# A change to a kernel

A Trainium2 kernel in Tile for eight cores. Each change is traced through the code before it is run; then its result is given, and at the end why.

## The inputs

From the reference program:

~~~python
D_MODEL = 1024
BATCH = 1
SEQ = 512
DEPTH = 1
DEC_BATCH = 1
DEC_SEQ = 2048
PAST_LEN = 128
MIX_WIDTH = D_MODEL
FOURIER_WIDTH = D_MODEL // 2
N_FOURIER_GROUPS = 4
FOURIER_GROUP = FOURIER_WIDTH // N_FOURIER_GROUPS
HEAD_DIM = 64
N_HEADS = (MIX_WIDTH - FOURIER_WIDTH) // HEAD_DIM
N_KV_HEADS = 2
Q_PER_KV = N_HEADS // N_KV_HEADS
ATTN_WIDTH = N_HEADS * HEAD_DIM
KV_WIDTH = N_KV_HEADS * HEAD_DIM
IN_WIDTH = FOURIER_WIDTH + ATTN_WIDTH + 2 * KV_WIDTH
WINDOW = 128
BLOCK = 128
D_FF = 4 * D_MODEL
LN_EPS = 1e-5
DEEPNORM_ALPHA = (2.0 * DEPTH) ** 0.25
DEEPNORM_BETA = (8.0 * DEPTH) ** -0.25
NEG_BIG = -1e30
kernel_name = 'hymba_fnet_swa_alibi_deepnorm_encoder'
_drawn_inputs = setup_float32
def setup_float32(seed: int = 0) -> dict:
    key = jax.random.key(0)
    ks = jax.random.split(key, 16)
    f32 = jnp.float32
    nrm = lambda k, shape, s: jax.random.normal(k, shape, f32) * s
    return {
        'x_prompt': nrm(ks[0], (BATCH, SEQ, D_MODEL), 1.0),
        'x_sample': nrm(ks[1], (DEC_BATCH, DEC_SEQ, D_MODEL), 1.0),
        'ln_emb_g': 1.0 + nrm(ks[2], (D_MODEL,), 0.02),
        'ln_emb_b': nrm(ks[3], (D_MODEL,), 0.02),
        'w_in': nrm(ks[4], (DEPTH, D_MODEL, IN_WIDTH), D_MODEL ** -0.5),
        'w_fourier': nrm(ks[5], (DEPTH, N_FOURIER_GROUPS, FOURIER_GROUP, FOURIER_GROUP), FOURIER_GROUP ** -0.5),
        'sink_logits': nrm(ks[6], (DEPTH, N_HEADS), 0.5),
        'w_out': nrm(ks[7], (DEPTH, MIX_WIDTH, D_MODEL), DEEPNORM_BETA * MIX_WIDTH ** -0.5),
        'ln_mix_g': 1.0 + nrm(ks[8], (DEPTH, D_MODEL), 0.02),
        'ln_mix_b': nrm(ks[9], (DEPTH, D_MODEL), 0.02),
        'w_ff1': nrm(ks[10], (DEPTH, D_MODEL, D_FF), D_MODEL ** -0.5),
        'w_ff2': nrm(ks[11], (DEPTH, D_FF, D_MODEL), DEEPNORM_BETA * D_FF ** -0.5),
        'ln_ffn_g': 1.0 + nrm(ks[12], (DEPTH, D_MODEL), 0.02),
        'ln_ffn_b': nrm(ks[13], (DEPTH, D_MODEL), 0.02),
    }
def setup_float32(seed=0):
    import zlib
    import numpy as np
    out = dict(_drawn_inputs(seed))
    spreads = {}
    factors = {'ln_emb_b': 2.796,
     'sink_logits': 8.0,
     'ln_mix_g': 7.653,
     'ln_mix_b': 7.287,
     'ln_ffn_g': 8.284,
     'ln_ffn_b': 7.924}
    for name, (base, spread) in spreads.items():
        noise = np.random.default_rng([zlib.crc32(name.encode()), seed]).standard_normal(out[name].shape)
        drawn = base * np.exp(spread * noise) if base else spread * noise
        out[name] = __import__('jax').numpy.asarray(drawn.astype(out[name].dtype))
    for name, factor in factors.items():
        out[name] = (out[name] * factor).astype(out[name].dtype)
    return out
def setup_inputs():
    return {k: jnp.asarray(v).astype(jnp.bfloat16) for k, v in setup_float32(0).items()}
~~~

## The kernel

This version passes the check below. Parts that the changes do not touch are left out, as marked.

~~~python
import ml_dtypes
import numpy as np
import concourse.bass as bass
import concourse.tile as tile
from concourse import mybir
from concourse.expressions import smax, smin
from concourse.libnrt import (
    PhysicalAddress,
    get_dma_mask_from_physical,
    logical_to_physical_core_id,
)
BF = mybir.dt.bfloat16
F32 = mybir.dt.float32
ALU = mybir.AluOpType
ACTF = mybir.ActivationFunctionType
AX = mybir.AxisListType
GROUPS = [list(range(8))]
ALPHA = 2.0 ** 0.25
# ... lines 19 to 22 left out
    return {
        "x_sample": (None, CORES, None),
        "x_prompt": (None, CORES, None),
    }
def _tables():
    bf = ml_dtypes.bfloat16
    c = np.arange(128)
    ang = 2 * np.pi * np.outer(c, c) / 128
    C, S = np.cos(ang), np.sin(ang)
    chan = np.zeros((8, 128, 2, 2, 128))
    for r in range(8):
        a, b = r >> 2, (r >> 1) & 1
        phi = (-1.0) ** a * (1j ** b)
        chan[r, :, 0, 0], chan[r, :, 0, 1] = C, S
        chan[r, :, 1, 0] = phi.real * C - phi.imag * S
        chan[r, :, 1, 1] = phi.real * S + phi.imag * C
    seq = np.zeros((2, 128, 2, 2, 4, 512))
    seqp = np.zeros((2, 64, 2, 4, 256))
    for sh in range(2):
        for kk in range(2):
            s = 4 * np.arange(512) + 2 * kk + sh
            for j in range(4):
                th = 2 * np.pi * (np.outer(128 * j + np.arange(128), s) % 2048) / 2048
                seq[sh, :, kk, 0, j] = np.cos(th) / 512
                seq[sh, :, kk, 1, j] = -np.sin(th) / 512
        s = 2 * np.arange(256) + sh
        for j in range(4):
            th = 2 * np.pi * (np.outer(64 * j + np.arange(64), s) % 512) / 512 - (np.pi / 2) * (j >> 1) * sh
            seqp[sh, :, 0, j] = np.cos(th) / 256
            seqp[sh, :, 1, j] = -np.sin(th) / 256
    dist = np.zeros((8, 2, 64, 5, 320))
    for r in range(8):
        for s in range(5):
            if s < 4:
                q = 256 * r + 64 * s + np.arange(64)
                k = 256 * r + 64 * (s - 2) + np.arange(320)
                n = 2048
            else:
                q = 64 * r + np.arange(64)
                k = 64 * min(max(r - 2, 0), 3) + np.arange(320)
                n = 512
            rel = np.abs(k[None, :] - q[:, None])
            ok = (rel <= 128) & (k >= 0)[None, :] & (k < n)[None, :]
            dist[r, :, :, s] = np.where(ok, -rel, MASK)
    diag = np.zeros((128, 5, 128))
    diag[:, 0] = np.eye(128)
    isl = np.zeros((128, 4))
    for i in range(4):
        slope = np.repeat([2.0 ** -(i + 1), 2.0 ** -(i + 5)], 64)
        diag[:, 1 + i] = np.diag(slope)
        isl[:, i] = 1.0 / slope
    tabs = [np.ascontiguousarray(t.astype(np.float32).astype(bf)) for t in
            (chan.reshape(8, 128, 512), seq.reshape(2, 128, 8192), seqp.reshape(2, 64, 2048),
             dist.reshape(8, 128, 1600), diag.reshape(128, 640), isl)]
    pair = 0.5 * (np.arange(128)[:, None] % 64 == np.arange(128)[None, :] % 64)
    return tabs + [np.ascontiguousarray(pair.astype(np.float32))]
def kernel(tc, ins, outs):
    nc = tc.nc
    chan_d, seq_d, seqp_d, dist_d, diag_d, isl_d, pair_d = [
        nc.inline_tensor(t, name=f"tab{i}") for i, t in enumerate(_tables())]
    pid_sp = nc.sync.partition_id()
    pid_v = nc.vector.partition_id()
    prev_v = nc.vector.snap(smax(pid_v, 1) - 1)
    next_v = nc.vector.snap(smin(pid_v + 1, 7))
    win_v = nc.vector.snap(smin(smax(pid_v, 2) - 2, 3))
    sh_sp = nc.sync.snap(pid_sp % 2)
    def load(out, in_):
        return nc.sync.dma_start(out=out, in_=in_)
    def bcast(v, n, p=128):
        return bass.AP(tensor=v.tensor, offset=v.offset, ap=[[0, p], [1, n]])
    xs, xp = ins["x_sample"][0], ins["x_prompt"][0]
    w_in, w_out, w_f = ins["w_in"][0], ins["w_out"][0], ins["w_fourier"][0]
    w_ff1, w_ff2 = ins["w_ff1"][0], ins["w_ff2"][0]
    def vec(name):
        v = ins[name]
        return v[:] if len(v.shape) == 1 else v[0]
    NT = [128, 128, 64]
    NC = [1024, 1024, 512]
    COL = [0, 128, 256]
    per = tc.alloc_tile_pool(name="per", bufs=1)
# ... lines 103 to 109 stand in the diff
        return psum.tile(shape, dt, name=name, tag="b1", bufs=4)
    x0 = [per.tile([128, NC[t]], BF, name=f"x0_{t}") for t in range(3)]
    x1 = [per.tile([128, NC[t]], BF, name=f"x1_{t}") for t in range(3)]
    def vec_tiles(nm, tag):
        return (per.tile([128, 2, 1024], BF, name=f"v{nm}", tag=f"v{tag}"),
                per.tile([128, 2, 512], BF, name=f"w{nm}", tag=f"w{tag}"))
    def load_vec(tiles, nm):
        for i, gb in enumerate("gb"):
            v = vec(f"ln_{nm}_{gb}")
            load(tiles[0][:, i, :], bcast(v, 1024))
            for c in range(2):
                load(tiles[1][64 * c:64 * c + 64, i, :], bcast(v[512 * c:512 * c + 512], 512, 64))
    vec_e = vec_tiles("e", "e")
    vec_m = vec_tiles("m", "m")
    diag = per.tile([128, 5, 128], BF, name="diag")
    pair = per.tile([128, 128], F32, name="pair")
    gbr = per.tile([32, 128], BF, name="gbr")
    gbT = per.tile([128, 32], F32, name="gbT")
    epst = per.tile([128, 1], F32, name="epst")
# ... lines 129 to 134 stand in the diff
        return early.tile(shape, dt, name=name, tag=tag or name, **kw)
    xin = et([128, 2560], "xin")
    x0T = et([128, 8, 320], "x0T")
    win = et([128, 8, 1280], "win")
    chan = et([128, 2, 2, 128], "chan")
    wf = et([128, 4, 128], "wf")
    seq = et([128, 2, 2, 4, 512], "seq")
    seqp = et([64, 2, 4, 256], "seqp")
    dist = et([128, 5, 320], "dist")
# ... lines 144 to 155 stand in the diff
    xv = [xin[:, 0:1024], xin[:, 1024:2048], xin[:, 2048:2560]]
    load(xv[0], xs[0:128, :])
    load(xv[1], xs[128:256, :])
    for c in range(2):
        load(xv[2][64 * c:64 * c + 64, :], xp[:, 512 * c:512 * c + 512])
    load(diag[:].rearrange("p a b -> p (a b)"), diag_d[:, :])
    for i, nm in enumerate(["ln_emb_g", "ln_emb_b", "ln_mix_g", "ln_mix_b"]):
        load(gbr[8 * i:8 * i + 8, :], vec(nm).rearrange("(k p) -> k p", p=128))
# ... lines 164 to 228 stand in the diff
        for k in range(8):
            if t < 2:
                nc.tensor.matmul(p[:], x0T[:, k, COL[t]:COL[t] + 128], win[:, k, 1152:1280],
                                 start=(k == 0), stop=(k == 7))
            else:
                for c in range(2):
                    nc.tensor.matmul(p[64 * c:64 * c + 64], x0T[:, k, 256:320], win[:, k, 1152:1280],
                                     start=(k == 0), stop=(k == 7))
        c0 = [256, 384, 576][t]
        nc.scalar.copy(kvm[:, c0:c0 + 128], p[:])
    def proj(c0):
        p = ps1([128, 320], F32, "pj")
        for k in range(8):
            nc.tensor.matmul(p[:], win[:, k, c0:c0 + 128], x0T[:, k, :], start=(k == 0), stop=(k == 7))
        return p
# ... lines 244 to 266 stand in the diff
        (nc.vector.tensor_copy if g % 2 else nc.scalar.copy)(uT[:, g, :], p[:])
    zs = et([128, 8, 2, 256], "zs", tag="P0")
    zp = et([64, 8, 256], "zp", tag="P1")
    for t in range(3):
        n = NT[t]
        for sh in range(2):
            p = ps2("pab")
            for g in range(4):
                nc.tensor.matmul(p[0:n, g // 2, 256 * (g % 2):256 * (g % 2) + 256],
                                 uT[:, g, COL[t]:COL[t] + n],
                                 mb[:, sh, g].rearrange("p a d -> p (a d)"),
                                 start=(g % 2 == 0), stop=True, skip_group_check=True)
            src = p[0:n].rearrange("p a (b f) -> p (a b) f", b=2)
            if t < 2:
                dst = zs[:].rearrange("p (g h) j f -> p g h j f", h=2)[:, :, sh, t, :]
# ... lines 282 to 313 stand in the diff
            for a in range(2):
                c0 = 512 + 256 * a + 64 * i
                nc.tensor.matmul(p[64 * a:64 * a + 64], win[:, k, c0:c0 + 64], x0T[:, k, :],
                                 start=(k == 0), stop=(k == 7))
        pv = p[:].rearrange("p (s q) -> p s q", s=5)
        nc.scalar.activation(qbd[0:64, i, :, 0:64], pv[0:64], ACTF.Copy, scale=0.125)
        nc.vector.tensor_scalar(qbd[64:128, i, :, 64:128], pv[64:128], 0.125, None, ALU.mult)
    nc.vector.tensor_tensor(skc[:], sinkb[:], isl[:], ALU.mult)
    KW = et([128, 4, 128], "KW")
    VW = et([128, 4, 128], "VW")
    KP = et([128, 5, 64], "KP")
    nc.vector.tensor_copy(KW[:, 1:3, :].rearrange("p a b -> p (a b)"), kvm[:, 0:256])
    nc.vector.tensor_copy(KW[:, 0:1, :], KV[:, bass.ds(prev_v, 1), 128:256])
    nc.vector.tensor_copy(KW[:, 3:4, :], KV[:, bass.ds(next_v, 1), 0:128])
    nc.vector.tensor_copy(VW[:, 1:3, :].rearrange("p a b -> p (a b)"), kvm[:, 256:512])
    nc.vector.tensor_copy(VW[:, 0:1, :], KV[:, bass.ds(prev_v, 1), 384:512])
    nc.vector.tensor_copy(VW[:, 3:4, :], KV[:, bass.ds(next_v, 1), 256:384])
    nc.vector.tensor_copy(KP[:], KV[:, bass.ds(win_v, 5), 512:576])
    nc.vector.tensor_copy(VP[0:64, :, :], KV[0:64, bass.ds(win_v, 5), 576:704][:, 0:5:2, :])
    nc.vector.tensor_copy(VP[64:128, 0:2, :], KV[64:128, bass.ds(win_v, 5), 576:704][:, 1:5:2, :])
    KWf = KW[:].rearrange("p a b -> p (a b)")
    KPf = KP[:].rearrange("p a b -> p (a b)")
    Pb = [et([128, 4, 448], f"Pb{i}", tag=f"P{i}") for i in range(2)]
# ... lines 337 to 349 stand in the diff
            i = 2 * h + u
            nc.tensor.matmul(p[:, u, 1:321], diag[:, 1 + i, :], dist[:, s, :], start=True, stop=False,
                             skip_group_check=True)
# ... lines 353 to 358 stand in the diff
        for u in range(2):
            i = 2 * h + u
            nc.scalar.activation(Pb[odd][:, i, d0:d0 + 321], p[:, u, rng], ACTF.Exp, bias=ngm[:, i:i + 1],
                                 accum_out=sm[:, i:i + 1])
    def T(s, h):
        odd = s % 2
        tp = ps1([128, 2, 3, 128], BF, "ptp")
        for u in range(2):
            for b in range(3):
                c0 = 128 * b + (0 if odd else 64)
# ... lines 369 to 374 stand in the diff
        for u in range(2):
            for b in range(3):
                vv = VW[:, s // 2 + b, :] if s < 4 else VP[:, b, :]
                nc.tensor.matmul(po[s][:, 2 * h + u, :], PT[s, h][:, u, b, :], vv,
                                 start=(b == 0), stop=(b == 2), skip_group_check=True)
# ... lines 380 to 402 stand in the diff
        Xf = X[:].rearrange("p r j f -> p (r j) f")
        nc.vector.tensor_tensor(V[:], Xf[:, 0:8, :], Xf[:, 8:16, :], ALU.add)
        nc.vector.tensor_tensor(Y[:, 0], V[:, 0:4], V[:, 4:8], ALU.add)
        nc.vector.tensor_tensor(Y[:, 1], V[:, 0:4], V[:, 4:8], ALU.subtract)
        nc.vector.tensor_tensor(YP[:], XP[:, 0:4], XP[:, 4:8], ALU.add)
    def F2(kk):
        if kk < 2:
            p = ps1([128, 512], F32, "pf")
            for j in range(4):
                for ab in range(2):
                    nc.tensor.matmul(p[:], Y[:, kk, j, 128 * ab:128 * ab + 128], seq[:, kk, ab, j, :],
                                     start=(j == 0 and ab == 0), stop=(j == 3 and ab == 1))
            nc.scalar.copy(os_[:, :, :, :, kk], p[:].rearrange("p (s j m) -> p s j m", s=8, j=2))
        else:
            p = ps1([128, 256], F32, "pfp")
            for j in range(4):
                for ab in range(2):
# ... lines 420 to 456 stand in the diff
            for c in range(2):
# ... lines 458 to 470 stand in the diff
    for c in range(1, 4):
        load_ff1(c)
    ff2 = late.tile([128, 32, 1024], BF, name="ff2")
    hT = per.tile([128, 32, 320], BF, name="hT", tag="wo")
    vec_f = vec_tiles("f", "e")
    load_vec(vec_f, "ffn")
    f2v = w_ff2.rearrange("(k p) f -> p k f", p=128)
    for q in range(16):
        load(ff2[:, 2 * q:2 * q + 2, :], f2v[:, 2 * q:2 * q + 2, :])
    def ffn1(f, lo, hi):
        p = ps1([128, hi - lo], F32, "pff")
        for k in range(8):
            nc.tensor.matmul(p[:], ff1[f // 8][:, k, 128 * (f % 8):128 * (f % 8) + 128], x1T[:, k, lo:hi],
                             start=(k == 0), stop=(k == 7))
# ... lines 485 to 499 stand in the diff
        for arm in tc.SwitchCoreId([mybir.EngineType.Pool], n=512):
            rank = arm.logical % 8
            base = arm.logical - rank
            me = arm.pa.phys
            phys = [logical_to_physical_core_id(base + k, arm.node_id_4 & 1, trn_type="TRN2") for k in range(8)]
            if rank:
                pa = PhysicalAddress.from_phys(phys[0])
                cc.remote_dma(recv[:, rank - 1], y, remote_sem=sem, pid=pa.pnc, routing_id=pa.rid,
                              dma_engine_mask=get_dma_mask_from_physical(me, phys[0]))
            else:
                cc.wait_entry_barrier(synchronizes=[recv[:]])
# ... lines 511 to 563 stand in the diff
    per.release()
~~~

## The check

Each version is built for the chip and then run in the instruction-level simulator with its race detector on. The run must end, and the outputs must be finite and agree with the reference within bounds. A version can fail by a data race, a semaphore race, a deadlock, NaN or inf, wrong values, a read of memory that it has not written, or a refusal by the build. The simulator fills memory that was never written with NaN and refuses most reads of bytes that still belong to an earlier tile. Tile gives a tile its slot at its first write; tiles of one tag take their slots in the order in which the code first writes them, while other ready work may be reordered; a deadlock over slots is found when the kernel is built.

## Change 1, to the kernel above

~~~diff
--- before.py
+++ after.py
@@ -103,7 +103,7 @@
     small = tc.alloc_tile_pool(name="small", bufs=2)
     psum = tc.alloc_tile_pool(name="psum", bufs=1, space=bass.MemoryType.PSUM)
     def rtile(t):
-        return small.tile([128, NC[t]], F32, name="r", tag="r" if t < 2 else "rp", bufs=2 if t < 2 else 1)
+        return small.tile([128, NC[t]], F32, name="r", tag="r" if t < 2 else "rp", bufs=2)
     def ps2(name):
         return psum.tile([128, 2, 512], F32, name=name, tag="b2", bufs=2)
     def ps1(shape, dt, name):
@@ -129,6 +129,9 @@
     x1T = per.tile([128, 8, 320], BF, name="x1T")
     wo = per.tile([128, 8, 1024], BF, name="wo", tag="wo")
     ff1 = [per.tile([128, 8, 1024], BF, name="ff10", tag="ff10")]
+    order = tc.manual_schedule(engines={mybir.EngineType.PE, mybir.EngineType.Activation, mybir.EngineType.DVE,
+                                        mybir.EngineType.SP, mybir.EngineType.Pool})
+    order.__enter__()
     early = tc.alloc_tile_pool(name="early", bufs=1)
     def et(shape, name, dt=BF, tag=None, bufs=None):
         kw = {} if bufs is None else {"bufs": bufs}
@@ -144,12 +147,19 @@
     isl = et([128, 4], "isl")
     sinkb = et([128, 4], "sinkb")
     skc = et([128, 4], "skc")
-    warm = et([128, 512], "warm", tag="KV")
+    warm = et([128, 512], "warm", tag="ha")
     qbd = et([128, 4, 5, 128], "qbd")
     VP = et([128, 3, 128], "VP")
+    KV = et([128, 8, 704], "KV")
+    X = et([128, 8, 2, 256], "X")
+    XP = et([64, 8, 256], "XP")
+    hf = et([128, 2, 8, 64], "hf")
+    hfp = et([128, 8, 32], "hfp")
+    cc_ctx = tc.collective(replica_groups=GROUPS, shared_outs=[KV[:], X[:], XP[:], hf[:], hfp[:]], sems=3)
+    cc = cc_ctx.__enter__()
     nc.vector.memset(warm[:], 0.0)
     nc.vector.memset(epst[:], EPS)
-    nc.gpsimd.memset(qbd[:], 0.0)
+    nc.gpsimd.memset(qbd[:].bitcast(mybir.dt.uint32), 0)
     nc.gpsimd.memset(VP[64:128, 2, :], 0.0)
     dummy = small.tile([128, 1], F32, name="dummy")
     nc.scalar.activation(dummy[:], epst[:], ACTF.Sqrt)
@@ -164,65 +174,88 @@
     load(pair[:], pair_d[:, :])
     wv = w_in.rearrange("(k p) f -> p k f", p=128)
     load(win[:, :, 1024:1280], wv[:, :, 1024:1280])
+    load(win[:, :, 0:256], wv[:, :, 0:256])
     load(chan[:].rearrange("p a b c -> p (a b c)"), chan_d[bass.ds(pid_sp, 1)].rearrange("o p f -> p (o f)"))
     load(wf[:], w_f.rearrange("g c d -> c g d"))
-    load(win[:, :, 0:256], wv[:, :, 0:256])
     load(win[:, :, 256:512], wv[:, :, 256:512])
-    for _ in range(8):
+    load(isl[:], isl_d[:, :])
+    for a in range(2):
+        load(sinkb[64 * a:64 * a + 64, :], bcast(ins["sink_logits"][0][4 * a:4 * a + 4], 4, 64))
+    load(win[:, :, 512:768], wv[:, :, 512:768])
+    load(win[:, :, 768:1024], wv[:, :, 768:1024])
+    for _ in range(10):
         p = ps1([128, 512], F32, "pwarm")
         nc.tensor.matmul(p[:], warm[:, 0:128], warm[:], start=True, stop=True)
-    def stats(src, t, ncol):
+    def stats(src, ncol):
         nch = ncol // 512
         st = small.tile([128, nch, 6], F32, name="st", tag=f"st{nch}")
         for c in range(nch):
             nc.vector.bn_stats(st[:, c, :], src[:, 512 * c:512 * c + 512])
         return st
-    def finish_stats(st, paired):
+    def aggr(st):
         mv = small.tile([128, 2], F32, name="mv")
-        rs = small.tile([128, 1], F32, name="rs")
         nc.vector.bn_aggr(mv[:], st[:].rearrange("p a b -> p (a b)"))
-        if paired:
-            pp = ps1([128, 2], F32, "pstat")
-            nc.tensor.matmul(pp[:], pair[:], mv[:], start=True, stop=True)
-            mu = small.tile([128, 2], F32, name="mu")
-            nc.vector.tensor_copy(mu[:], pp[:])
-            d = small.tile([128, 1], F32, name="dl")
-            nc.vector.tensor_tensor(d[:], mv[:, 0:1], mu[:, 0:1], ALU.subtract)
-            nc.vector.scalar_tensor_tensor(mv[:, 1:2], d[:], d[:], mu[:, 1:2], ALU.mult, ALU.add)
-            mv = [mu[:, 0:1], mv[:, 1:2]]
-        else:
-            mv = [mv[:, 0:1], mv[:, 1:2]]
-        nc.scalar.activation(rs[:], mv[1], ACTF.Sqrt, bias=epst[:])
+        return mv
+    def combine(mv):
+        pp = ps1([128, 2], F32, "pstat")
+        nc.tensor.matmul(pp[:], pair[:], mv[:], start=True, stop=True)
+        mu = small.tile([128, 2], F32, name="mu")
+        nc.vector.tensor_copy(mu[:], pp[:])
+        d = small.tile([128, 1], F32, name="dl")
+        nc.vector.tensor_tensor(d[:], mv[:, 0:1], mu[:, 0:1], ALU.subtract)
+        nc.vector.scalar_tensor_tensor(mv[:, 1:2], d[:], d[:], mu[:, 1:2], ALU.mult, ALU.add)
+        return mu[:, 0:1], mv[:, 1:2]
+    def std(var, scale=1.0):
+        rs = small.tile([128, 1], F32, name="rs", bufs=4)
+        nc.scalar.activation(rs[:], var, ACTF.Sqrt, bias=epst[:], scale=scale)
+        return rs
+    def normalize(out, src, mu, rs):
         nc.vector.reciprocal(rs[:], rs[:])
-        return mv[0], rs[:]
-    def normalize(out, src, mu, rs):
-        nc.vector.tensor_scalar(out, src, mu, rs, ALU.subtract, ALU.mult)
-    def transpose_scaled(src, t, dst, base):
+        nc.vector.tensor_scalar(out, src, mu, rs[:], ALU.subtract, ALU.mult)
+    def transposes(src, t):
         nb = NC[t] // 128
         tp = ps1([128, nb, 128], BF, "tp")
         for b in range(nb):
             nc.tensor.transpose(tp[:, b, :], src[:, 128 * b:128 * b + 128], diag[:, 0, :])
+        return tp
+    def evac_scaled(tp, t, dst, base, on_dve):
         for k in range(8):
             g, bb = gbT[:, base + k:base + k + 1], gbT[:, base + 8 + k:base + 9 + k]
             o = dst[:, k, COL[t]:COL[t] + NT[t]]
             i = tp[:, k, :] if t < 2 else tp[:, k % 4, 64 * (k // 4):64 * (k // 4) + 64]
-            if k % 2:
+            if k in on_dve:
+                nc.vector.tensor_scalar(o, i, g, bb, ALU.mult, ALU.add)
+            else:
                 nc.scalar.activation(o, i, ACTF.Identity, bias=bb, scale=g)
-            else:
-                nc.vector.tensor_scalar(o, i, g, bb, ALU.mult, ALU.add)
     def affine_pool(x, t, vt):
         v = vt[0] if t < 2 else vt[1]
         nc.gpsimd.tensor_tensor(x[:], x[:], v[:, 0, :], ALU.mult)
         nc.gpsimd.tensor_tensor(x[:], x[:], v[:, 1, :], ALU.add)
-    for t in range(3):
-        st = stats(xv[t], t, NC[t])
-        mu, rs = finish_stats(st, t == 2)
-        normalize(x0[t][:], xv[t], mu, rs)
-        if t == 0:
-            pg = ps1([128, 32], BF, "pg")
-            nc.tensor.transpose(pg[:], gbr[:], diag[0:32, 0, 0:32])
-            nc.scalar.copy(gbT[:], pg[:])
-        transpose_scaled(x0[t], t, x0T, 0)
+    junk = small.tile([128, 1024], BF, name="junk", tag="y")
+    s1 = small.tile([128, 2], F32, name="s1")
+    nc.scalar.activation(junk[:], xv[1], ACTF.Identity, scale=1.0 / 1024, accum_out=s1[:, 0:1])
+    mv0 = aggr(stats(xv[0], 1024))
+    stp = stats(xv[2], 512)
+    rs0 = std(mv0[:, 1:2])
+    nc.scalar.activation(junk[:], xv[1], ACTF.Square, scale=1.0 / 32, accum_out=s1[:, 1:2])
+    normalize(x0[0][:], xv[0], mv0[:, 0:1], rs0)
+    mvp = aggr(stp)
+    pg = ps1([128, 32], BF, "pg")
+    nc.tensor.transpose(pg[:], gbr[:], diag[0:32, 0, 0:32])
+    nc.scalar.copy(gbT[:], pg[:])
+    nv1 = small.tile([128, 1], F32, name="nv1")
+    nc.vector.scalar_tensor_tensor(nv1[:], s1[:, 0:1], s1[:, 0:1], s1[:, 1:2], ALU.mult, ALU.subtract)
+    rs1 = std(nv1[:], -1.0)
+    tp0 = transposes(x0[0], 0)
+    mup, varp = combine(mvp)
+    rsp = std(varp)
+    normalize(x0[1][:], xv[1], s1[:, 0:1], rs1)
+    tp1 = transposes(x0[1], 1)
+    evac_scaled(tp0, 0, x0T, 0, (0, 2, 4, 6))
+    normalize(x0[2][:], xv[2], mup, rsp)
+    tpp = transposes(x0[2], 2)
+    evac_scaled(tp1, 1, x0T, 0, (0, 2, 4, 6))
+    evac_scaled(tpp, 2, x0T, 0, (0, 2, 4, 6))
     kvm = et([128, 704], "kvm")
     for t in range(3):
         p = ps1([128, 128], F32, "pv")
@@ -244,23 +277,22 @@
     p = proj(1024)
     nc.vector.tensor_copy(kvm[:, 0:256], p[:, 0:256])
     nc.vector.tensor_copy(kvm[:, 512:576], p[:, 256:320])
-    KV = et([128, 8, 704], "KV")
-    with tc.collective(replica_groups=GROUPS, shared_outs=[KV[:]], sems=1) as cc:
-        inc = cc.remote_dma_broadcast_einops(KV[:], kvm[:], remote_sem=cc.sems[0], repeat="R p f -> S p R f")
-        cc.wait_inc(cc.sems[0], inc, acquire=[KV[:]])
-    nc.vector.memset(win[0:1, 0:1, 512:514], 0.0)
-    load(win[:, :, 512:768], wv[:, :, 512:768])
-    load(win[:, :, 768:1024], wv[:, :, 768:1024])
+    inc_kv = cc.remote_dma_broadcast_einops(KV[:], kvm[:], remote_sem=cc.sems[0], repeat="R p f -> S p R f")
+    sv = seq[:].rearrange("p a b c d -> p (a b c d)")
+    nc.gpsimd.memset(sv[0:1, 0:2], 0.0)
+    def load_seq(q):
+        load(sv[:, q * 2048:(q + 1) * 2048],
+             seq_d[bass.ds(sh_sp, 1)].rearrange("o p f -> p (o f)")[:, q * 2048:(q + 1) * 2048])
+    load_seq(0)
     load(dist[:].rearrange("p a b -> p (a b)"), dist_d[bass.ds(pid_sp, 1)].rearrange("o p f -> p (o f)"))
-    load(isl[:], isl_d[:, :])
-    for a in range(2):
-        load(sinkb[64 * a:64 * a + 64, :], bcast(ins["sink_logits"][0][4 * a:4 * a + 4], 4, 64))
+    load_seq(1)
     mb = et([128, 2, 4, 2, 128], "mb")
     for sh in range(2):
         for ab in range(2):
             p = ps1([128, 512], F32, "pm")
             nc.tensor.matmul(p[:], chan[:, sh, ab, :], wf[:].rearrange("p g d -> p (g d)"), start=True, stop=True)
-            nc.scalar.copy(mb[:, sh, :, ab, :], p[:].rearrange("p (g d) -> p g d", g=4))
+            (nc.vector.tensor_copy if ab else nc.scalar.copy)(
+                mb[:, sh, :, ab, :], p[:].rearrange("p (g d) -> p g d", g=4))
     uT = et([128, 4, 320], "uT")
     for g in range(4):
         p = proj(128 * g)
@@ -282,32 +314,17 @@
             else:
                 dst = zp[:].rearrange("p (g h) f -> p g h f", h=2)[:, :, sh, :]
             (nc.vector.tensor_copy if sh == 0 else nc.scalar.copy)(dst, src)
-    X = et([128, 8, 2, 256], "X")
-    XP = et([64, 8, 256], "XP")
-    with tc.collective(replica_groups=GROUPS, shared_outs=[X[:], XP[:]], sems=1) as cc:
-        inc = cc.remote_dma_broadcast_einops(
-            X[:].rearrange("p r j f -> p r (j f)"), zs[:].rearrange("p r j f -> p r (j f)"),
-            remote_sem=cc.sems[0], rearrange="R p S f -> S p R f")
-        inc += cc.remote_dma_broadcast_einops(XP[:], zp[:], remote_sem=cc.sems[0], rearrange="R p S f -> S p R f")
-        cc.wait_inc(cc.sems[0], inc, acquire=[X[:], XP[:]])
-    sv = seq[:].rearrange("p a b c d -> p (a b c d)")
-    nc.vector.memset(sv[0:1, 0:2], 0.0)
-    for q in range(4):
-        load(sv[:, q * 2048:(q + 1) * 2048],
-             seq_d[bass.ds(sh_sp, 1)].rearrange("o p f -> p (o f)")[:, q * 2048:(q + 1) * 2048])
+    cc.wait_inc(cc.sems[0], inc_kv, acquire=[KV[:]])
+    inc_x = cc.remote_dma_broadcast_einops(
+        X[:].rearrange("p r j f -> p r (j f)"), zs[:].rearrange("p r j f -> p r (j f)"),
+        remote_sem=cc.sems[1], rearrange="R p S f -> S p R f")
+    inc_x += cc.remote_dma_broadcast_einops(XP[:], zp[:], remote_sem=cc.sems[1], rearrange="R p S f -> S p R f")
+    nc.gpsimd.memset(sv[0:1, 4096:4098], 0.0)
+    load_seq(2)
+    load_seq(3)
     load(seqp[:].rearrange("p a b c -> p (a b c)"), seqp_d[bass.ds(sh_sp, 1)].rearrange("o p f -> p (o f)"))
     load_vec(vec_e, "emb")
-    wov = w_out.rearrange("(k p) f -> p k f", p=128)
-    for q in range(4):
-        load(wo[:, 2 * q:2 * q + 2, :], wov[:, 2 * q:2 * q + 2, :])
-    load_vec(vec_m, "mix")
-    f1v = w_ff1.rearrange("(k p) f -> p k f", p=128)
-    def load_ff1(c):
-        for q in range(4):
-            load(ff1[c][:, :, 256 * q:256 * q + 256], f1v[:, :, 1024 * c + 256 * q:1024 * c + 256 * q + 256])
-    load_ff1(0)
-    for t in range(3):
-        affine_pool(x0[t], t, vec_e)
+    cc.wait_inc(cc.sems[1], inc_x, acquire=[X[:], XP[:]])
     for i in range(4):
         p = ps1([128, 320], F32, "pq")
         for k in range(8):
@@ -337,13 +354,12 @@
     nc.gpsimd.memset(Pb[0][:, :, 384:448], 0.0)
     nc.gpsimd.memset(Pb[1][:, :, 0:64], 0.0)
     ha = et([128, 4, 320], "ha")
-    sms, psc, PT, po = {}, {}, {}, {}
+    sms, PT, po, sps = {}, {}, {}, {}
     def S(s, h):
         odd = s % 2
         if h == 0:
             sms[s] = (small.tile([128, 4], F32, name="sm"), small.tile([128, 4], F32, name="ngm"))
-        sm, ngm = sms[s]
-        p = ps2("psc")
+        p = sps[s, h] = ps2("psc")
         kk = KWf[:, 64 * s:64 * s + 320] if s < 4 else KPf
         sc = 321 if odd else 0
         for u in range(2):
@@ -353,6 +369,10 @@
             nc.tensor.matmul(p[:, u, sc:sc + 1], diag[:, 1 + i, :], skc[:, i:i + 1], start=False, stop=False,
                              skip_group_check=True)
             nc.tensor.matmul(p[:, u, 1:321], qbd[:, i, s, :], kk, start=False, stop=True, skip_group_check=True)
+    def E(s, h):
+        odd = s % 2
+        sm, ngm = sms[s]
+        p = sps[s, h]
         rng = slice(odd, odd + 321)
         nc.vector.tensor_reduce(ngm[:, 2 * h:2 * h + 2], p[:, :, rng], AX.X, ALU.max, negate=True)
         d0 = 64 if odd else 63
@@ -369,6 +389,7 @@
                 nc.tensor.transpose(tp[:, u, b, :], Pb[odd][:, 2 * h + u, c0:c0 + 128], diag[:, 0, :])
         PT[s, h] = et([128, 2, 3, 128], "PT", bufs=3)
         (nc.scalar.copy if h == 0 else nc.vector.tensor_copy)(PT[s, h][:], tp[:])
+    obs = {}
     def PV(s, h):
         if h == 0:
             po[s] = ps1([128, 4, 128], F32, "po")
@@ -380,23 +401,23 @@
         if h == 1:
             sm = sms[s][0]
             nc.vector.reciprocal(sm[:], sm[:])
-            ob = et([128, 4, 64], "ob", bufs=2)
+            ob = obs[s] = et([128, 4, 64], "ob", bufs=2)
             for a in range(2):
                 rr = slice(64 * a, 64 * a + 64)
                 nc.vector.tensor_tensor(ob[rr], po[s][rr, :, rr], sm[rr].unsqueeze(2).to_broadcast([64, 4, 64]),
                                         ALU.mult)
-            tp = ps1([128, 2, 128], BF, "obt")
-            for ip in range(2):
-                nc.tensor.transpose(tp[:, ip, :], ob[:, 2 * ip:2 * ip + 2, :].rearrange("p a b -> p (a b)"),
-                                    diag[:, 0, :])
-            nc.scalar.copy(ha[:, :, 64 * s:64 * s + 64].rearrange("p (a i) q -> p i a q", a=2),
-                           tp[:].rearrange("p i (a q) -> p i a q", a=2))
+    def O(s):
+        ob = obs[s]
+        tp = ps1([128, 2, 128], BF, "obt")
+        for ip in range(2):
+            nc.tensor.transpose(tp[:, ip, :], ob[:, 2 * ip:2 * ip + 2, :].rearrange("p a b -> p (a b)"),
+                                diag[:, 0, :])
+        nc.scalar.copy(ha[:, :, 64 * s:64 * s + 64].rearrange("p (a i) q -> p i a q", a=2),
+                       tp[:].rearrange("p i (a q) -> p i a q", a=2))
     Y = et([128, 2, 4, 256], "Y", tag="mb")
     YP = et([64, 4, 256], "YP", tag="uT")
     os_ = et([128, 8, 2, 32, 2], "os")
     op_ = et([128, 8, 32], "op")
-    hf = et([128, 2, 8, 64], "hf")
-    hfp = et([128, 8, 32], "hfp")
     hn = et([128, 4, 320], "hn")
     def fold():
         V = et([128, 8, 256], "V", tag="xin")
@@ -420,37 +441,34 @@
                     nc.tensor.matmul(p[:], YP[:, j, 128 * ab:128 * ab + 128], seqp[:, ab, j, :],
                                      start=(j == 0 and ab == 0), stop=(j == 3 and ab == 1))
             nc.vector.tensor_copy(op_[:], p[:].rearrange("p (s m) -> p s m", s=8))
+    wov = w_out.rearrange("(k p) f -> p k f", p=128)
+    f1v = w_ff1.rearrange("(k p) f -> p k f", p=128)
+    def load_ff1(c):
+        for q in range(4):
+            load(ff1[c][:, :, 256 * q:256 * q + 256], f1v[:, :, 1024 * c + 256 * q:1024 * c + 256 * q + 256])
     def a2a2():
-        with tc.collective(replica_groups=GROUPS, shared_outs=[hf[:], hfp[:]], sems=1) as cc:
-            osv = os_[:].rearrange("p s j m k -> p s j (m k)")
-            inc = 0
-            for j in range(2):
-                inc += cc.remote_dma_broadcast_einops(hf[:, j], osv[:, :, j], remote_sem=cc.sems[0],
-                                                      rearrange="R p S f -> S p R f")
-            inc += cc.remote_dma_broadcast_einops(hfp[:], op_[:], remote_sem=cc.sems[0],
+        osv = os_[:].rearrange("p s j m k -> p s j (m k)")
+        inc = 0
+        for j in range(2):
+            inc += cc.remote_dma_broadcast_einops(hf[:, j], osv[:, :, j], remote_sem=cc.sems[2],
                                                   rearrange="R p S f -> S p R f")
-            cc.wait_inc(cc.sems[0], inc, acquire=[hf[:], hfp[:]])
+        inc += cc.remote_dma_broadcast_einops(hfp[:], op_[:], remote_sem=cc.sems[2],
+                                              rearrange="R p S f -> S p R f")
+        nc.gpsimd.memset(wo[0:1, 0:1, 0:2], 0.0)
+        for q in [2, 3, 0, 1]:
+            load(wo[:, 2 * q:2 * q + 2, :], wov[:, 2 * q:2 * q + 2, :])
+        load_ff1(0)
+        load_vec(vec_m, "mix")
+        affine_pool(x0[0], 0, vec_e)
+        cc.wait_inc(cc.sems[2], inc, acquire=[hf[:], hfp[:]])
         for j in range(2):
             nc.gpsimd.tensor_copy(hn[:, :, 128 * j:128 * j + 128].rearrange("p g (u h) -> p g u h", h=2),
                                   hf[:, j].rearrange("p (g h) u -> p g u h", h=2))
         nc.gpsimd.tensor_copy(hn[:, :, 256:320].rearrange("p g (u h) -> p g u h", h=2),
                               hfp[:].rearrange("p (g h) u -> p g u h", h=2))
-    units = [(s, h) for s in range(5) for h in range(2)]
-    for n in range(12):
-        if n < 10:
-            S(*units[n])
-        if 1 <= n < 11:
-            T(*units[n - 1])
-        if n >= 2:
-            PV(*units[n - 2])
-        if n == 3:
-            fold()
-        if n in (4, 5, 6):
-            F2([2, 0, 1][n - 4])
-        if n == 6:
-            a2a2()
-    nc.scalar.activation(dummy[:], epst[:], ACTF.Sqrt)
-    def w_out_tile(t):
+        affine_pool(x0[1], 1, vec_e)
+        affine_pool(x0[2], 2, vec_e)
+    def w_out_mm(t):
         p = ps2("pwo") if t < 2 else ps1([128, 512], F32, "pwp")
         for k in [4, 5, 6, 7, 0, 1, 2, 3]:
             lhsT = (ha[:, k - 4] if k >= 4 else hn[:, k])[:, COL[t]:COL[t] + NT[t]]
@@ -458,13 +476,45 @@
                 o = p[:, c, :] if t < 2 else p[64 * c:64 * c + 64, :]
                 nc.tensor.matmul(o, lhsT, wo[:, k, 512 * c:512 * c + 512], start=(k == 4), stop=(k == 3),
                                  skip_group_check=True)
+        return p
+    def ln1_stats(t, p):
         r = rtile(t)
         nc.vector.scalar_tensor_tensor(r[:], x0[t][:], ALPHA,
                                        p[:].rearrange("p a b -> p (a b)") if t < 2 else p[:], ALU.mult, ALU.add)
-        mu, rs = finish_stats(stats(r, t, NC[t]), t == 2)
-        normalize(x1[t][:], r[:], mu, rs)
-    for t in range(3):
-        w_out_tile(t)
+        return r, aggr(stats(r, NC[t]))
+    units = [(s, h) for s in range(5) for h in range(2)]
+    fold()
+    for n in range(12):
+        if n < 10:
+            S(*units[n])
+            E(*units[n])
+        if n == 1:
+            F2(0)
+            F2(1)
+            F2(2)
+            a2a2()
+        if n >= 4 and n % 2 == 0:
+            O((n - 4) // 2)
+        if 1 <= n < 11:
+            T(*units[n - 1])
+        if n == 10:
+            pw0 = w_out_mm(0)
+            r0, mv0 = ln1_stats(0, pw0)
+        if n >= 2:
+            PV(*units[n - 2])
+    nc.scalar.activation(dummy[:], epst[:], ACTF.Sqrt)
+    rs0 = std(mv0[:, 1:2])
+    normalize(x1[0][:], r0[:], mv0[:, 0:1], rs0)
+    pw1 = w_out_mm(1)
+    O(4)
+    tp0 = transposes(x1[0], 0)
+    evac_scaled(tp0, 0, x1T, 16, (0, 2, 4, 6))
+    r1, mv1 = ln1_stats(1, pw1)
+    pwp = w_out_mm(2)
+    rs1 = std(mv1[:, 1:2])
+    normalize(x1[1][:], r1[:], mv1[:, 0:1], rs1)
+    rp, mvp = ln1_stats(2, pwp)
+    cc_ctx.__exit__(None, None, None)
     early.release()
     late = tc.alloc_tile_pool(name="late", bufs=1, reuse_waits="tile")
     ff1 += [late.tile([128, 8, 1024], BF, name=f"ff1{c}", tag=f"ff1{c}") for c in range(1, 4)]
@@ -485,15 +535,28 @@
         rl = small.tile([128, 320], BF, name="rl", bufs=3)
         nc.scalar.activation(rl[:, lo:hi], p[:], ACTF.Relu)
         nc.vector.tensor_tensor(hT[:, f, lo:hi], rl[:, lo:hi], rl[:, lo:hi], ALU.mult)
-    transpose_scaled(x1[0], 0, x1T, 16)
-    for f in range(8):
+    ffn1(0, 0, 128)
+    mup, varp = combine(mvp)
+    rsp = std(varp)
+    tp1 = transposes(x1[1], 1)
+    evac_scaled(tp1, 1, x1T, 16, (0, 2, 4, 6))
+    ffn1(1, 0, 128)
+    normalize(x1[2][:], rp[:], mup, rsp)
+    ffn1(2, 0, 128)
+    ffn1(3, 0, 128)
+    tpp = transposes(x1[2], 2)
+    evac_scaled(tpp, 2, x1T, 16, (0, 2, 4, 6))
+    for f in range(4, 8):
         ffn1(f, 0, 128)
-    transpose_scaled(x1[1], 1, x1T, 16)
-    transpose_scaled(x1[2], 2, x1T, 16)
+    for t in range(3):
+        affine_pool(x1[t], t, vec_m)
+    xr = [small.tile([128, 512], BF, name=f"xr{i}", bufs=1) for i in range(2)]
+    for i in range(2):
+        for c in range(2):
+            load(xr[i][64 * c:64 * c + 64, :], x1[1][64 * i:64 * i + 64, 512 * c:512 * c + 512])
+    xr.append(x1[2])
     for f in range(8):
         ffn1(f, 128, 320)
-    for t in range(3):
-        affine_pool(x1[t], t, vec_m)
     for f in range(8, 32):
         ffn1(f, 0, 320)
     def gather(cc, sem, y, recv):
@@ -511,53 +574,79 @@
                 tot = sum(bin(get_dma_mask_from_physical(phys[k], me)).count("1") for k in range(1, 8))
                 cc.wait_inc(sem, tot, acquire=[recv[:]])
     recvs = []
-    for t in range(3):
-        recv = (per if t == 0 else late).tile([128, 7, NC[t]], BF, name=f"recv{t}", tag=["ff10", "ff11", "ff12"][t])
+    for t in range(4):
+        recv = (per if t == 0 else late).tile([128, 7, 512 if t else 1024], BF, name=f"recv{t}", tag=f"ff1{t}")
         nc.gpsimd.memset(recv[:].bitcast(mybir.dt.uint32), 0)
         recvs.append(recv)
-    with tc.collective(replica_groups=GROUPS, shared_outs=[v[:] for v in recvs], sems=3) as cc:
-        for t in range(3):
-            recv = recvs[t]
-            nco = NC[t]
-            st = small.tile([128, 2, 6], F32, name="stf")
-            r = rtile(t)
-            if t < 2:
-                p = ps2("pf2")
-                for k in range(32):
-                    for c in range(2):
-                        nc.tensor.matmul(p[:, c, :], hT[:, k, COL[t]:COL[t] + 128],
-                                         ff2[:, k, 512 * c:512 * c + 512], start=(k == 0), stop=(k == 31))
-                nc.vector.scalar_tensor_tensor(r[:], x1[t][:], ALPHA, p[:].rearrange("p a b -> p (a b)"),
-                                               ALU.mult, ALU.add)
-                for c in range(2):
-                    nc.vector.bn_stats(st[:, c, :], r[:, 512 * c:512 * c + 512])
-            else:
-                p = ps1([128, 512], F32, "pf2p")
+    def ffn2_part(n, p, ks, cs=slice(0, 512)):
+        w = cs.stop - cs.start
+        for k in ks:
+            for c in range(2):
+                rhs = ff2[:, k, 512 * c + cs.start:512 * c + cs.stop]
+                if n == 0:
+                    nc.tensor.matmul(p[:, c, :], hT[:, k, 0:128], rhs, start=(k == 0), stop=(k == 31))
+                else:
+                    nc.tensor.matmul(p[64 * c:64 * c + 64, cs], hT[:, k, 64 + 64 * n:128 + 64 * n], rhs,
+                                     start=(k == 0), stop=(k == 31), skip_group_check=True)
+    def finish(n, r, mu, rs):
+        nco = 512 if n else 1024
+        y = small.tile([128, nco], BF, name="y", tag="yp" if n else "y")
+        vv = vec_f[1] if n else vec_f[0]
+        normalize(y[:], r[:], mu, rs)
+        nc.vector.tensor_tensor(y[:], y[:], vv[:, 0, :], ALU.mult)
+        nc.vector.tensor_tensor(y[:], y[:], vv[:, 1, :], ALU.add)
+        recv = recvs[n]
+        gather(cc, cc.sems[n], y[:], recv)
+        if n == 0:
+            ov = outs[1][0].rearrange("(r j p) d -> j p r d", r=8, j=2)[0]
+            load(ov[:, 0, :], y[:])
+            load(ov[:, 1:8, :], recv[:])
+        else:
+            if n < 3:
+                ov = outs[1][0].rearrange("(r j k) (c d) -> j c k r d", r=8, j=4, c=2)[n + 1]
+            else:
+                ov = outs[0][0].rearrange("(r k) (c d) -> c k r d", r=8, c=2)
+            for c in range(2):
+                load(ov[c][:, 0, :], y[64 * c:64 * c + 64])
+            for c in range(2):
+                load(ov[c][:, 1:8, :], recv[64 * c:64 * c + 64])
+    with tc.collective(replica_groups=GROUPS, shared_outs=[v[:] for v in recvs], sems=4) as cc:
+        p = ps2("pf2")
+        ffn2_part(0, p, range(32))
+        r = rtile(0)
+        nc.vector.scalar_tensor_tensor(r[:], x1[0][:], ALPHA, p[:].rearrange("p a b -> p (a b)"),
+                                       ALU.mult, ALU.add)
+        mv = aggr(stats(r, 1024))
+        rs = std(mv[:, 1:2])
+        finish(0, r, mv[:, 0:1], rs)
+        prev = None
+        for n in range(1, 4):
+            p = ps1([128, 512], F32, "pf2h")
+            r = small.tile([128, 512], F32, name="rp", tag="rp", bufs=2)
+            if n < 3:
+                ffn2_part(n, p, range(8))
+            else:
+                ffn2_part(n, p, range(16), slice(0, 256))
+            if prev is not None:
+                mu, var = combine(prev[1])
+                finish(n - 1, prev[0], mu, std(var))
+            if n < 3:
+                ffn2_part(n, p, range(8, 32))
+                nc.vector.scalar_tensor_tensor(r[:], xr[n - 1][:], ALPHA, p[:], ALU.mult, ALU.add)
+                st = stats(r, 512)
+            else:
+                ffn2_part(n, p, range(16, 32), slice(0, 256))
+                st = small.tile([128, 2, 6], F32, name="stf")
                 for hh in range(2):
                     cs = slice(256 * hh, 256 * hh + 256)
-                    for k in range(32):
-                        for c in range(2):
-                            nc.tensor.matmul(p[64 * c:64 * c + 64, cs], hT[:, k, 256:320],
-                                             ff2[:, k, 512 * c + 256 * hh:512 * c + 256 * hh + 256],
-                                             start=(k == 0), stop=(k == 31), skip_group_check=True)
-                    nc.vector.scalar_tensor_tensor(r[:, cs], x1[t][:, cs], ALPHA, p[:, cs], ALU.mult, ALU.add)
+                    if hh:
+                        ffn2_part(n, p, range(32), cs)
+                    nc.vector.scalar_tensor_tensor(r[:, cs], xr[n - 1][:, cs], ALPHA, p[:, cs], ALU.mult, ALU.add)
                     nc.vector.bn_stats(st[:, hh, :], r[:, cs])
-            mu, rs = finish_stats(st, t == 2)
-            y = small.tile([128, nco], BF, name="y", tag="y" if t < 2 else "yp")
-            vv = vec_f[0] if t < 2 else vec_f[1]
-            normalize(y[:], r[:], mu, rs)
-            nc.vector.tensor_tensor(y[:], y[:], vv[:, 0, :], ALU.mult)
-            nc.vector.tensor_tensor(y[:], y[:], vv[:, 1, :], ALU.add)
-            gather(cc, cc.sems[t], y[:], recv)
-            if t < 2:
-                ov = outs[1][0].rearrange("(r j p) d -> j p r d", r=8, j=2)[t]
-                load(ov[:, 0, :], y[:])
-                load(ov[:, 1:8, :], recv[:])
-            else:
-                ov = outs[0][0].rearrange("(r k) (c d) -> c k r d", r=8, c=2)
-                for c in range(2):
-                    load(ov[c][:, 0, :], y[64 * c:64 * c + 64])
-                    load(ov[c][:, 1:8, :], recv[64 * c:64 * c + 64])
+            prev = (r, aggr(st))
+        mu, var = combine(prev[1])
+        finish(3, prev[0], mu, std(var))
+    order.__exit__(None, None, None)
     late.release()
     psum.release()
     small.release()
~~~

### Trace

1. Hunks, in order.
- `rtile` "rp" goes from 1 to 2 bufs.
- `manual_schedule` opens on all five engines.
- `warm` moves to tag "ha". KV, X, XP, hf and hfp are declared early under one collective with 3 semaphores. `qbd` is cleared as uint32.
- Loads are reordered and there are ten warm matmuls.
- Statistics split into `aggr`, `combine` and `std`. Tile 1 gets its sums on ScalarE through `junk` (tag "y") and `s1`.
- The KV and X exchanges become send then later wait; seq loads move.
- S splits into S and E, and O leaves PV.
- `a2a2` uses `cc.sems[2]` and holds the wo, ff1 and vec_m loads.
- `w_out` is interleaved, the first tile at n == 10.
- FFN1 is interleaved and `xr` is added.
- FFN2 becomes one 128-row part and three 64-row parts, with four recv tiles and four semaphores.

2. Is the ScalarE variance right? `Square` with scale 1/32 sums x²/1024 and `Identity` with scale 1/1024 sums the mean. `nv1` = mean² − E[x²] = −var, and `std(nv1[:], -1.0)` takes sqrt(var + eps). `normalize` takes the reciprocal once. The algebra holds.

3. Can the opening deadlock on b1 (4 slots)? First writes on PE after the warm tiles are pg, tp0, pstat, tp1, tpp. The fifth, tpp, takes pg's slot, freed by `nc.scalar.copy(gbT...)`, which comes earlier on ScalarE. tpp also needs x0[2], normalized after `evac_scaled(tp0...)`. DVE reaches that with no need of tpp, so there is no cycle.

4. Do late exchanges land in live memory? `warm` no longer shares KV's tag, and X, XP, hf and hfp have tags of their own. KV is acquired with sems[0] before KW, X with sems[1] before `fold`, and hf with sems[2] before hn. Each stream has its own semaphore, so a KV increment cannot meet an X wait. Every core issues its X sends before the X wait and its hf sends before the hf wait, so Pool order makes no circle.

5. Zs shares P0 with Pb[0]. Is zs still being sent when Pb is cleared? sems[1] counts arrivals, not this core's own sends. The send names `zs[:]` as its input, and Tile draws write-after-read edges from recorded operands. Nothing printed removes that edge.

6. Attention loop.
- n=0: `fold` has come first, then S(0,0), E(0,0).
- n=1: S, E of (0,1); F2(0), F2(1), F2(2), the sends; T(0,0). F2's three b1 tiles are each evacuated by a copy that follows.
- n=4: S, E of (2,0); O(0); T(1,1); PV(1,0). E(2,0) writes the third `sm`, whose slot held sms[0], last used by PV(0,1) at n=3.
- PT: T(n+1) precedes PV(n), so two are live against bufs=3.
- `ob`: O(s) runs at n=2s+4 and ob[s+2] is written at n=2s+7.
- n=10: O(3), T(4,1), w_out_mm(0), PV(4,0). pw0 reads ha columns 0:128, from O(0) and O(1) at n=4 and 6. Its b2 slot was released by E(4,0) at n=8.
- n=11: PV(4,1). Then pw1 reads columns 128:256, from O(2) and O(3), and O(4) precedes pwp. No unwritten ha column is read.

7. Loads of wo wait for the Pool memset after the third send. SP is not needed by any earlier Pool step there, so PE only stalls. The vec_f load follows affine_pool(x0[2]), which follows the hf wait. There is no ring.

8. FFN2 indices. hT columns `64 + 64 * n` are 128:192, 192:256 and 256:320 for n=1,2,3. `xr[i]` puts x1[1] rows 64i:64i+64, column half c, on partitions 64c, matching p. Its DMA follows `affine_pool(x1[1])`. The output view with j=4 and index n+1 gives rows 128:192 and 192:256 of each 256. All match.

9. In the 64-row parts c=0 and c=1 write different quadrants, and the Trainium skill's PSUM page gives `first_mm` a zero region of bank × written quadrants, so neither clears the other's bits. For n=3 the 0:256 columns finish all 32 k before columns 256:512 start. Pausing a group for `combine` uses another b1 bank. The sums hold.

10. Recv tiles: t=0 uses per's ff10 (14336 of 16384 bytes) and t=1..3 use late's ff11 to ff13. All are cleared before the collective, and each has its own semaphore.

11. Space is near the limit, so bytes per partition, padded to 32.
per: x0+x1 10240, vectors 12288, diag 1280, pair 512, gbr 256, gbT 128, epst 32, x1T 5120, wo/hT 20480, ff10 16384 = 66720.

12. early: xin 5120, x0T 5120, win 20480, chan+wf 2048, seq 16384, seqp 4096, dist 3200, isl/sinkb/skc 96, ha 2560, qbd 5120, VP 768, KV 11264, X 8192, XP 4096, hf+hfp 2560, kvm 1408, mb 4096, uT 2560, P0+P1 12288, KW+VW+KP 2688, PT 4608, ob 1024, os+op 2560, hn 2560 = 124896.

13. small: r 8192, rp 4096, y 4096, yp 2048, xr 2048, rl 1920, and the little tiles (dummy, st1, st2, mv, mu, dl, rs×4, s1, nv1, sm, ngm, stf) 960 = 23360.

14. Sum: 66720 + 124896 + 23360 = 214976 bytes. The Trainium skill's SBUF page puts usable space at about 208 KiB, 212992 bytes. The excess is 1984. The kernel before the change lacks the second rp buffer (2048), xr (2048), two rs buffers (64), s1 and nv1 (128): 210688, which fits, agreeing with its pass. late is 114688, smaller than early, so the early phase is the peak.

15. Could small's late-only tags escape the peak? `small` is opened before `early` and released after `late`, so its slots, xr and yp included, belong to a pool live throughout. Nothing printed places xr in early's freed space, though the printed lines do not show when a pool's bytes are fixed. That is the one opening for a fit.

16. Weighing. Order, semaphores, indices and PSUM flags close. The remaining fault is the SBUF total, over by about 2 KB when pools are counted whole, and it would be met at build time on every schedule. The forecast is a refusal for lack of space, with real doubt, since the margin is small and the limit is given as approximate.

Verdict before the run: the build refuses it (chance of passing: 50 in 100).

### Result

The version was refused by the build.

~~~text
ValueError: Not enough space for pool "early" with 121.96875 kb per partition, max_allocated=0 in MemoryType.SB. There was 119.875 kb per partition left
Pool allocated at kernel.py:157
~~~

## Trying a fix

Step 14 found this fault. Pool "early" asks for 121.96875 kb, its 124896 bytes, against 119.875 kb left, 122752 bytes: 2144 short, not 1984. `xr` and the doubled "rp" sit in `small`, live throughout, though `xr` and the second "rp" buffer serve only after `early` is released.

~~~diff
--- before.py
+++ after.py
@@ -104,5 +104,5 @@
     psum = tc.alloc_tile_pool(name="psum", bufs=1, space=bass.MemoryType.PSUM)
     def rtile(t):
-        return small.tile([128, NC[t]], F32, name="r", tag="r" if t < 2 else "rp", bufs=2)
+        return small.tile([128, NC[t]], F32, name="r", tag="r" if t < 2 else "rp", bufs=2 if t < 2 else 1)
     def ps2(name):
         return psum.tile([128, 2, 512], F32, name=name, tag="b2", bufs=2)
@@ -551,5 +551,5 @@
     for t in range(3):
         affine_pool(x1[t], t, vec_m)
-    xr = [small.tile([128, 512], BF, name=f"xr{i}", bufs=1) for i in range(2)]
+    xr = [late.tile([128, 512], BF, name=f"xr{i}", tag=f"xr{i}") for i in range(2)]
     for i in range(2):
         for c in range(2):
@@ -623,5 +623,5 @@
         for n in range(1, 4):
             p = ps1([128, 512], F32, "pf2h")
-            r = small.tile([128, 512], F32, name="rp", tag="rp", bufs=2)
+            r = late.tile([128, 512], F32, name="rp", tag="rp", bufs=2)
             if n < 3:
                 ffn2_part(n, p, range(8))
~~~

`small` gives up 2048 bytes of `xr` and 2048 of "rp", so 126848 bytes are left and `early` fits with 1952 spare. `late` grows from 114688 to 120832 bytes and fits too. The one "rp" slot left in `small` serves one `rtile(2)`. For the bytes they take from `early`, moved tiles wait only for uses that all come before them. The chief risk is a fault that the refusal hid, in the manual order or the exchanges. Chance of passing: 72 in 100.

The patched version passed the check.

The run confirms that the patched version builds and passes the simulator; it was not run on a chip. The patch cures the fault and keeps the change, with both FFN2 "rp" buffers. The moved tiles may wait for uses of `early`'s bytes. Each move frees 2048 of the 2144 missing bytes, so neither suffices alone. One "rp" slot in `small` would also serve FFN2, since `finish` reads `prev[0]` before the next `r` is written.

## Why change 1 failed

The deciding rule comes from the message: a pool must fit whole in what is left when it is placed. A pool that stays allocated across phases counts in full at the peak of another pool, whichever phase its tiles serve.

What protected these lines before the change was a margin of 2144 bytes by the build's own count. The change added 4288 bytes to `small`, where step 14 lists them, and took that margin twice over. A cure has to take at least the missing bytes out of the peak, and tiles first written after `early.release()` can go to `late`, which has room.

On a chip. The build refuses this version, so no program exists and nothing reaches a chip.

The trace in hindsight. The verdict before the run, a refusal for lack of space, was right, though it was given only even odds. Steps 11 to 14 decided it.

Step 14 is false in one number, "The excess is 1984", which the first try corrected. The tile sums in steps 11 and 13, 66720 and 23360, recount correctly, so the 160 bytes lie in the assumed 212992 limit or in an allocation that the printed lines do not show.

Step 7 is too broad in "Loads of wo wait for the Pool memset". The memset writes only `wo[0:1, 0:1, 0:2]`, bytes that only the load with `q` equal to 0 overwrites, so the loads issued before it, with `q` equal to 2 and 3, do not wait for it. The step's conclusion, that there is no ring, does not depend on this.

Step 15's doubt, whether late-only tags of `small` escape the peak, is settled. The printed sums come within 160 bytes of the build's count only with `small` counted whole, and the repair works by moving `xr` and the FFN2 "rp" buffers out of it. The deadlock, ordering and PSUM conclusions of steps 3 to 10 could not be tested by the refused build. The patched version leaves the lines they rest on as they were, and its pass agrees with them in the simulator.

To carry over. When a change adds tiles or buffers to a pool that stays allocated across phases, add that pool's padded bytes, with those of the other pools live at the time, to the largest phase pool, even where the new tiles are used only later. If the total comes near the approximate 208 KiB, treat a margin of a few hundred bytes as undecided.
